# A change to a kernel

A Trainium2 kernel in Tile for eight cores. Each change is traced through the code before it is run; then its result is given, and at the end why.

## The inputs

From the reference program:

~~~python
D_MODEL = 2048
BATCH = 1
SEQ = 256
DEPTH = 2
GRID_W = 64
N_MIXERS = 2
HEAD_DIM = 128
A_HEADS = 16
A_KV_HEADS = 4
ROPE_THETA = 10000.0
A_Q_BLOCK = 128
A_QKV_WIDTH = (A_HEADS + 2 * A_KV_HEADS) * HEAD_DIM
B_GROUPS = ((128, 1), (512, 4), (2048, 16))
B_HEADS_PER_GROUP = 8
B_Q_BLOCK = 64
B_WIDTH = len(B_GROUPS) * B_HEADS_PER_GROUP * HEAD_DIM
B_QKV_WIDTH = 3 * B_WIDTH
REL_BUCKETS = 32
REL_MAX_DISTANCE = 1024
D_FF = 5632
CONV_WIDTH = 3
EPS = 1e-6
NEG_INF = -1e30
N_A_LAYERS = (DEPTH + 1) // 2
N_B_LAYERS = DEPTH // 2
kernel_name = "hybrid_axial_gqa_dilated_convffn_encoder"
_drawn_inputs = setup_float32
def setup_float32(seed: int = 0) -> dict:
    key = jax.random.key(0)
    ks = jax.random.split(key, 16)
    f32 = jnp.float32
    nrm = lambda k, shape, sc: jax.random.normal(k, shape, f32) * sc
    return {
        "x": jax.random.normal(ks[0], (BATCH, SEQ, D_MODEL), f32),
        "a_w_qkv": nrm(ks[1], (N_A_LAYERS, D_MODEL, A_QKV_WIDTH), D_MODEL ** -0.5),
        "a_w_o": nrm(ks[2], (N_A_LAYERS, A_HEADS * HEAD_DIM, D_MODEL), (A_HEADS * HEAD_DIM) ** -0.5),
        "a_q_gain": 1.0 + nrm(ks[3], (N_A_LAYERS, HEAD_DIM), 0.02),
        "a_k_gain": 1.0 + nrm(ks[4], (N_A_LAYERS, HEAD_DIM), 0.02),
        "b_w_qkv": nrm(ks[5], (N_B_LAYERS, D_MODEL, B_QKV_WIDTH), D_MODEL ** -0.5),
        "b_w_o": nrm(ks[6], (N_B_LAYERS, B_WIDTH, D_MODEL), B_WIDTH ** -0.5),
        "rel_bias": nrm(ks[7], (REL_BUCKETS, len(B_GROUPS) * B_HEADS_PER_GROUP), 0.5),
        "mix_norm": 1.0 + nrm(ks[8], (DEPTH, D_MODEL), 0.02),
        "ffn_norm": 1.0 + nrm(ks[9], (DEPTH, D_MODEL), 0.02),
        "w_up": nrm(ks[10], (DEPTH, D_MODEL, 2 * D_FF), D_MODEL ** -0.5),
        "conv_w": nrm(ks[11], (DEPTH, CONV_WIDTH, 2 * D_FF), CONV_WIDTH ** -0.5),
        "conv_b": nrm(ks[12], (DEPTH, 2 * D_FF), 0.01),
        "w_down": nrm(ks[13], (DEPTH, D_FF, D_MODEL), D_FF ** -0.5),
        "final_norm": 1.0 + nrm(ks[14], (D_MODEL,), 0.02),
    }
def setup_float32(seed=0):
    import zlib
    import numpy as np
    out = dict(_drawn_inputs(seed))
    spreads = {}
    factors = {'a_q_gain': 8.0,
     'a_k_gain': 8.0,
     'mix_norm': 8.0,
     'conv_b': 5.507,
     'final_norm': 21.625,
     'ffn_norm': 4.929,
     'rel_bias': 3.565}
    for name, (base, spread) in spreads.items():
        noise = np.random.default_rng([zlib.crc32(name.encode()), seed]).standard_normal(out[name].shape)
        drawn = base * np.exp(spread * noise) if base else spread * noise
        out[name] = __import__('jax').numpy.asarray(drawn.astype(out[name].dtype))
    for name, factor in factors.items():
        out[name] = (out[name] * factor).astype(out[name].dtype)
    return out
def setup_inputs():
    return {k: jnp.asarray(v).astype(jnp.bfloat16) for k, v in setup_float32(0).items()}
~~~

## The kernel

This version passes the check below.

~~~python
import math
import ml_dtypes
import numpy as np
import concourse.bass as bass
from concourse import mybir
BF = mybir.dt.bfloat16
F32 = mybir.dt.float32
F16 = mybir.dt.float16
I32 = mybir.dt.int32
ALU = mybir.AluOpType
ACTF = mybir.ActivationFunctionType
AX = mybir.AxisListType
G8 = [list(range(8))]
ALL = ("core_a", "core_b", "hbm")
EPS = 1e-6
SCALE = 128 ** -0.5
NEG = -1e30
FF = 704
def input_shard_spec():
    return {
        "a_w_o": (None, None, ALL),
        "b_w_o": (None, None, ALL),
        "w_down": (None, ALL, None),
        "ffn_norm": (None, ALL),
        "final_norm": (ALL,),
    }
def _bf(a):
    return np.ascontiguousarray(np.asarray(a, np.float32).astype(ml_dtypes.bfloat16))
def _bucket(rel):
    nb, max_exact = 16, 8
    base = np.where(rel > 0, nb, 0)
    n = np.abs(rel)
    nf = np.maximum(n, 1).astype(np.float32)
    large = max_exact + (
        np.log(nf / np.float32(max_exact)) / np.float32(math.log(1024 / max_exact)) * np.float32(nb - max_exact)
    ).astype(np.int32)
    large = np.minimum(large, nb - 1)
    return base + np.where(n < max_exact, n, large)
def _rope_tables():
    pos = np.arange(256)
    inv = (10000.0 ** (-np.arange(32, dtype=np.float64) / 32)).astype(np.float32)
    rows = (pos // 64).astype(np.float32)[:, None] * inv[None]
    cols = (pos % 64).astype(np.float32)[:, None] * inv[None]
    t = [np.cos(rows), np.cos(cols), -np.sin(rows), -np.sin(cols), np.sin(rows), np.sin(cols)]
    return np.stack(t, axis=1).astype(np.float32)
def kernel(tc, ins, outs):
    nc = tc.nc
    out = outs[0]
    pid = nc.sync.partition_id()
    ident_np = np.eye(128)
    c_ident = nc.inline_tensor(_bf(np.stack([ident_np, ident_np[::-1]], axis=1)), name="c_ident")
    c_identf = nc.inline_tensor(ident_np.astype(np.float32), name="c_identf")
    c_rope = nc.inline_tensor(np.ascontiguousarray(_rope_tables().reshape(2, 128, 6, 32).transpose(1, 0, 2, 3)), name="c_rope")
    delta = np.arange(511) - 255
    oh = np.zeros((32, 512), np.float32)
    oh[_bucket(delta), np.arange(511)] = 1.0
    c_oh = nc.inline_tensor(_bf(oh), name="c_oh")
    mk = np.full((24, 512), NEG, np.float32)
    for g, dil in enumerate((1, 4, 16)):
        ok = (np.abs(delta) <= 64 * dil) & (delta % dil == 0)
        mk[g * 8:(g + 1) * 8, :511][:, ok] = 0.0
    c_mask = nc.inline_tensor(mk, name="c_mask")
    with tc.sbuf_pool(name="const", bufs=1) as cp, tc.sbuf_pool(name="wts", bufs=1) as wp, \
            tc.sbuf_pool(name="big", bufs=1) as bp, tc.sbuf_pool(name="work", bufs=2) as kp, \
            tc.psum_pool(name="ps", bufs=7) as pp, tc.psum_pool(name="pw", bufs=1) as pw, \
            tc.tile_pool(name="dr", bufs=1, space=bass.MemoryType.DRAM) as dp:
        def bank(shape=(128, 512), dt=F32, name="bk"):
            return pp.tile(list(shape), dt, name=name, tag="bk")
        chain = []
        def after(inst, on, why):
            tc.add_manual_dep(inst.ins, on.ins.name, mybir.DependencyInfo(mybir.DependencyClass.Sync, mybir.DependencyReason.DATA), reason=why)
        def load(out_, in_, depth=3):
            d = nc.sync.dma_start(out=out_, in_=in_)
            if len(chain) >= depth:
                after(d, chain[-depth], "pace")
            chain.append(d)
            return d
        gates = {}
        def opens(name, inst):
            for d in gates.pop(name, []):
                after(d, inst, name)
        ordered = tc.manual_schedule(engines={mybir.EngineType.PE, mybir.EngineType.DVE, mybir.EngineType.Activation, mybir.EngineType.SP})
        ordered.__enter__()
        x_sb = [bp.tile([128, 2048], BF, name=f"x_sb{t}", tag=("A", "A2")[t]) for t in range(2)]
        ident = cp.tile([128, 2, 128], BF, name="ident")
        idb = ident[:, 0, :]
        flip = ident[:, 1, :]
        grow0 = cp.tile([16, 128], BF, name="grow0")
        grow = cp.tile([8, 128], BF, name="grow")
        rope = bp.tile([128, 2, 6, 32], F32, name="rope", tag="oy0")
        gqk = cp.tile([128, 2, 128], BF, name="gqk")
        nc.sync.dma_start(out=x_sb[0][:], in_=ins["x"][0, 0:128, :])
        nc.scalar.dma_start(out=ident[:], in_=c_ident[:, :, :])
        nc.scalar.dma_start(out=grow0[:], in_=ins["mix_norm"][0, :].rearrange("(k p) -> k p", p=128))
        nc.scalar.dma_start(out=gqk[:, 0, :], in_=ins["a_q_gain"][0, :].partition_broadcast(128))
        nc.scalar.dma_start(out=gqk[:, 1, :], in_=ins["a_k_gain"][0, :].partition_broadcast(128))
        nc.scalar.dma_start(out=rope[:], in_=c_rope[:, :, :, :])
        identf = cp.tile([128, 128], F32, name="identf")
        nc.scalar.dma_start(out=identf[:], in_=c_identf[:, :])
        wqa = wp.tile([128, 16, 512], BF, name="wqa", tag="wqa")
        aq = ins["a_w_qkv"]
        kv = pid // 2
        for c in range(4):
            rows = slice(c * 512, (c + 1) * 512)
            ks = slice(c * 4, (c + 1) * 4)
            nc.sync.dma_start(out=wqa[:, ks, 0:256], in_=aq[0, rows, bass.ds(pid * 256, 256)].rearrange("(k p) c -> p k c", p=128))
            nc.sync.dma_start(out=wqa[:, ks, 256:384], in_=aq[0, rows, bass.ds(kv * 128 + 2048, 128)].rearrange("(k p) c -> p k c", p=128))
            nc.sync.dma_start(out=wqa[:, ks, 384:512], in_=aq[0, rows, bass.ds(kv * 128 + 2560, 128)].rearrange("(k p) c -> p k c", p=128))
            if c == 0:
                nc.sync.dma_start(out=x_sb[1][:], in_=ins["x"][0, 128:256, :])
        def small(out_, in_):
            nc.sync.dma_start(out=out_, in_=in_)
        xres = cp.tile([128, 2, 256], BF, name="xres")
        small(xres[:], ins["x"][0, :, bass.ds(pid * 256, 256)].rearrange("(t p) c -> p t c", p=128))
        small(grow[0:4, :], ins["ffn_norm"][:, :].rearrange("l (k p) -> (l k) p", p=128))
        small(grow[4:6, :], ins["mix_norm"][1, bass.ds(pid * 256, 256)].rearrange("(k p) -> k p", p=128))
        small(grow[6:8, :], ins["final_norm"][:].rearrange("(k p) -> k p", p=128))
        onesw = bp.tile([128, 512], BF, name="onesw", tag="warm")
        nc.vector.memset(onesw[:], 1.0)
        onesf = cp.tile([128, 128], F32, name="onesf")
        nc.vector.memset(onesf[:], 1.0)
        oneb = cp.tile([128, 1], BF, name="oneb")
        nc.vector.memset(oneb[:], 1.0)
        nhalf = cp.tile([128, 4], F32, name="nhalf")
        nc.vector.memset(nhalf[:], -0.5)
        dummy = cp.tile([128, 1], F32, name="dummy")
        wbank = pw.tile([128, 512], F32, name="wbank")
        def warm(n, cols=512):
            a = onesw[:, 0:128]
            for _ in range(n):
                nc.tensor.matmul(wbank[:, 0:cols], a, onesw[:, 0:cols], start=True, stop=True)
        def preload(func):
            nc.scalar.activation(dummy[:], nhalf[:, 0:1], func)
        idh = cp.tile([128, 128], F16, name="idh")
        nc.vector.tensor_copy(idh[:], idb)
        ssx = cp.tile([128, 2], F32, name="ssx")
        junk = bp.tile([128, 2048], BF, name="junk", tag="hx0")
        xT = [bp.tile([128, 16, 128], BF, name=f"xT{t}", tag=("B", "B2")[t]) for t in range(2)]
        wqs = wqa[:].bitcast(F16)
        gTa = cp.tile([128, 16], F32, name="gTa")
        pq = [bank(), bank()]
        def x_in(t):
            nc.scalar.activation(junk[:], x_sb[t][:], ACTF.Square, accum_out=ssx[:, t:t + 1])
            for gk in range(2):
                pt = bank([128, 8, 128], BF)
                for k in range(8):
                    kb = gk * 8 + k
                    nc.tensor.transpose(pt[:, k, :], x_sb[t][:, kb * 128:(kb + 1) * 128], idb)
                nc.vector.tensor_copy(xT[t][:, gk * 8:(gk + 1) * 8, :], pt[:])
        def qkv_mm(c, t):
            for kb in range(c * 4, c * 4 + 4):
                nc.tensor.matmul(pq[t][:], xT[t][:, kb, :], wqs[:, kb, :], start=kb == 0, stop=kb == 15)
        def fold(c):
            for kb in range(c * 4, c * 4 + 4):
                nc.vector.tensor_scalar(wqs[:, kb, :], wqa[:, kb, :], gTa[:, kb:kb + 1], None, ALU.mult)
        preload(ACTF.Exp)
        x_in(0)
        pg = bank([128, 16], BF)
        nc.tensor.transpose(pg[:], grow0[:], idb[0:16, 0:16])
        nc.vector.tensor_copy(gTa[:], pg[:])
        fold(0)
        qkv_mm(0, 0)
        x_in(1)
        qkv_mm(0, 1)
        cg = bp.tile([128, 2, 3, 128], F32, name="cg", tag="act")
        sg = bp.tile([128, 2, 3, 128], F32, name="sg", tag="qkT")
        for t in range(2):
            for hh in range(3):
                gi = gqk[:, 0 if hh < 2 else 1, :].rearrange("p (a b c) -> p a b c", a=2, b=2)
                cv_ = cg[:, t, hh, :].rearrange("p (a b c) -> p a b c", a=2, b=2)
                sv_ = sg[:, t, hh, :].rearrange("p (a b c) -> p a b c", a=2, b=2)
                for b in range(2):
                    nc.gpsimd.tensor_tensor(cv_[:, :, b, :], rope[:, t, 0:2, :], gi[:, :, b, :], ALU.mult)
                    nc.gpsimd.tensor_tensor(sv_[:, :, b, :], rope[:, t, 2 + 2 * b:4 + 2 * b, :], gi[:, :, 1 - b, :], ALU.mult)
        rstd = cp.tile([128, 2], F32, name="rstd")
        rstd2 = cp.tile([128, 2], F32, name="rstd2")
        fold(1)
        for t in range(2):
            qkv_mm(1, t)
        nc.vector.tensor_scalar(rstd[:], ssx[:], 1.0 / 2048, EPS, ALU.mult, ALU.add)
        nc.vector.reciprocal(rstd2[:], rstd[:])
        nc.vector.tensor_scalar(rstd2[:], rstd2[:], 1.0 / 128, None, ALU.mult)
        nc.gpsimd.tensor_tensor(rstd[:], rstd[:], nhalf[:, 0:2], ALU.pow)
        fold(2)
        for t in range(2):
            qkv_mm(2, t)
        stok = cp.tile([128, 2], F32, name="stok")
        sinv = cp.tile([128, 2], F32, name="sinv")
        sbc = cp.tile([128, 256], F32, name="sbc")
        nc.vector.tensor_scalar(stok[:].bitcast(I32), rstd[:].bitcast(I32), 0x7F800000, None, ALU.bitwise_and)
        nc.vector.reciprocal(sinv[:], stok[:])
        for t in range(2):
            dg0 = kp.tile([128, 128], F32, name="dg")
            nc.vector.tensor_scalar(dg0[:], identf[:], stok[:, t:t + 1], None, ALU.mult)
            pb0 = bank([128, 128], F32)
            nc.tensor.matmul(pb0[:], onesf[:], dg0[:], start=True, stop=True)
            nc.scalar.copy(sbc[:, t * 128:(t + 1) * 128], pb0[:])
        fold(3)
        for t in range(2):
            qkv_mm(3, t)
        woa = [bp.tile([128, 8, 256], BF, name=f"woa{i}", tag=("A", "A2")[i]) for i in range(2)]
        crow = cp.tile([88, 128], BF, name="crow")
        cw = ins["conv_w"].rearrange("l t n -> (l t) n")
        cb = ins["conv_b"]
        aux = bp.tile([32, 2048], BF, name="aux", tag="B")
        oh_sb = aux[:, 0:512]
        ln = aux[0:24, 512:1024]
        mask_sb = aux[0:24, 1024:2048].bitcast(F32)
        rb = cp.tile([32, 24], BF, name="rb")
        smalls = []
        for gv in range(2):
            for lt in range(6):
                smalls.append((crow[gv * 30 + lt * 5:gv * 30 + lt * 5 + 5, :], cw[lt, bass.ds(pid * FF + gv * 5632, 640)].rearrange("(c p) -> c p", p=128)))
            smalls.append((crow[60:66, gv * 64:(gv + 1) * 64], cw[:, bass.ds(pid * FF + gv * 5632 + 640, 64)]))
            for l in range(2):
                smalls.append((crow[66 + gv * 10 + l * 5:71 + gv * 10 + l * 5, :], cb[l, bass.ds(pid * FF + gv * 5632, 640)].rearrange("(c p) -> c p", p=128)))
            smalls.append((crow[86:88, gv * 64:(gv + 1) * 64], cb[:, bass.ds(pid * FF + gv * 5632 + 640, 64)]))
        smalls += [(oh_sb, c_oh[:, :]), (mask_sb, c_mask[:, :]), (rb[:], ins["rel_bias"][:, :])]
        def some_small(n):
            for _ in range(min(n, len(smalls))):
                small(*smalls.pop(0))
        def load_up(l):
            w = wp.tile([128, 16, 2 * FF], BF, name=f"wup{l}", tag="wup")
            w5 = wp.tile([128, 16, 128], BF, name=f"w5{l}", tag="w5")
            for r in range(8):
                for gv in range(2):
                    d = load(w[:, r * 2:(r + 1) * 2, gv * FF:(gv + 1) * FF],
                         ins["w_up"][l, r * 256:(r + 1) * 256, bass.ds(pid * FF + gv * 5632, FF)].rearrange("(k p) c -> p k c", p=128))
                    if l == 0 and r >= 4:
                        gates.setdefault("up0", []).append(d)
                    some_small(2)
            return w, w5
        def load_down(l):
            w = wp.tile([128, 6, 2048], BF, name=f"wdn{l}", tag="wdn")
            for c in range(5):
                for h in range(2):
                    load(w[:, c, h * 1024:(h + 1) * 1024], ins["w_down"][l, c * 128:(c + 1) * 128, h * 1024:(h + 1) * 1024])
            load(w[0:64, 5, :], ins["w_down"][l, 640:704, :])
            return w
        for i in range(2):
            for h in range(2):
                load(woa[i][:, h * 4:h * 4 + 4], ins["a_w_o"][0, i * 1024 + h * 512:i * 1024 + h * 512 + 512].rearrange("(k p) c -> p k c", p=128))
                some_small(2)
        wup0 = load_up(0)
        some_small(99)
        qT = bp.tile([128, 3, 256], F32, name="qTa", tag="qTa")
        va = cp.tile([128, 2, 128], F16, name="va")
        cs = cp.tile([128, 2, 3], F32, name="cs")
        scq = cp.tile([128, 2, 2], F32, name="scq")
        nscq = cp.tile([128, 2, 2], F32, name="nscq")
        rq = [kp.tile([128, 3, 128], F32, name="t1", tag="wa") for _ in range(2)]
        rt = [kp.tile([128, 3, 128], F32, name="t2", tag="wb") for _ in range(2)]
        ptq = [bank([128, 3, 128], F32) for _ in range(2)]
        def head_ssq(t):
            for hh in (2, 0, 1):
                nc.scalar.activation(junk[:, hh * 128:(hh + 1) * 128], pq[t][:, hh * 128:(hh + 1) * 128], ACTF.Square, accum_out=cs[:, t, hh:hh + 1])
        def rope_mul(t, h0, h1):
            n = h1 - h0
            qk = pq[t][:, h0 * 128:h1 * 128]
            nc.vector.tensor_tensor(rq[t][:, h0:h1], qk.rearrange("p (h d) -> p h d", h=n), cg[:, t, h0:h1], ALU.mult)
            t2v = rt[t][:, h0:h1].rearrange("p h (a b c) -> p (h a) b c", a=2, b=2)
            qv = qk.rearrange("p (x b c) -> p x b c", x=2 * n, b=2)
            sgv = sg[:, t, h0:h1].rearrange("p h (a b c) -> p (h a) b c", a=2, b=2)
            for b in range(2):
                nc.vector.tensor_tensor(t2v[:, :, b, :], qv[:, :, 1 - b, :], sgv[:, :, b, :], ALU.mult)
        def rope_add(t, h0, h1):
            nc.vector.tensor_tensor(rq[t][:, h0:h1], rq[t][:, h0:h1], rt[t][:, h0:h1], ALU.add)
        def head_rstd(t):
            nc.vector.tensor_scalar(cs[:, t], cs[:, t], rstd2[:, t:t + 1], EPS, ALU.mult, ALU.add)
            nc.gpsimd.tensor_tensor(cs[:, t], cs[:, t], nhalf[:, 0:3], ALU.pow)
        def k_out(t):
            kk = kp.tile([128, 128], F32, name="kk", tag="dg")
            nc.vector.tensor_scalar(kk[:], rq[t][:, 2, :], cs[:, t, 2:3], rstd[:, t:t + 1], ALU.mult, ALU.mult)
            nc.tensor.transpose(ptq[t][:, 2, :], kk[:], identf[:])
            nc.scalar.copy(qT[:, 2, t * 128:(t + 1) * 128], ptq[t][:, 2])
        def q_out(t):
            for hh in range(2):
                nc.tensor.transpose(ptq[t][:, hh, :], rq[t][:, hh, :], identf[:])
            nc.scalar.copy(qT[:, 0:2, t * 128:(t + 1) * 128], ptq[t][:, 0:2])
        hres = cp.tile([128, 2, 256], F32, name="hres")
        gT = cp.tile([128, 8], F32, name="gT")
        head_ssq(0)
        rope_mul(0, 0, 3)
        head_rstd(0)
        rope_add(0, 0, 3)
        head_ssq(1)
        rope_mul(1, 2, 3)
        head_rstd(1)
        rope_add(1, 2, 3)
        prx = [bank([128, 2, 128], BF) for _ in range(2)]
        for t in range(2):
            for j in range(2):
                nc.tensor.transpose(prx[t][:, j, :], xres[:, t, j * 128:(j + 1) * 128], idb)
        pg = bank([128, 8], BF)
        nc.tensor.transpose(pg[:], grow[:], idb[0:8, 0:8])
        warm(2)
        q_out(0)
        warm(4)
        k_out(0)
        k_out(1)
        for t in range(2):
            nc.scalar.copy(hres[:, :, t * 128:(t + 1) * 128], prx[t][:])
            nc.scalar.activation(va[:, t, :], pq[t][:, 384:512], ACTF.Copy, scale=rstd[:, t:t + 1])
        rope_mul(1, 0, 2)
        rope_add(1, 0, 2)
        for t in range(2):
            nc.vector.tensor_scalar(scq[:, t], cs[:, t, 0:2], rstd[:, t:t + 1], SCALE, ALU.mult, ALU.mult)
        nc.vector.tensor_scalar(nscq[:], scq[:], -1.0, None, ALU.mult)
        def allgather(dst, src, stream):
            with tc.collective(replica_groups=G8, shared_outs=[dst], sems=1, stream=stream) as cc:
                (recv,) = cc.sems
                inc = cc.remote_dma_broadcast_einops(dst, src, remote_sem=recv, repeat="R p f -> S p R f")
                cc.wait_inc(recv, inc, acquire=[dst])
        def alltoall(dst, src, stream):
            with tc.collective(replica_groups=G8, shared_outs=[dst], sems=1, stream=stream) as cc:
                (recv,) = cc.sems
                inc = cc.remote_dma_broadcast_einops(dst, src, remote_sem=recv, rearrange="R p (S f) -> S p R f")
                cc.wait_inc(recv, inc, acquire=[dst])
        psc = [[bank([128, 256], F32) for _ in range(2)] for _ in range(2)]
        pA = [kp.tile([128, 2, 256], F16, name="pA", tag="wa") for _ in range(2)]
        mxA = cp.tile([128, 2, 2], F32, name="mxA")
        lsA = cp.tile([128, 2, 2], F32, name="lsA")
        pTA = [kp.tile([128, 2, 2, 128], F16, name="pT", tag="wb") for _ in range(2)]
        def a_max(t, hh):
            m = mxA[:, t, hh:hh + 1]
            nc.vector.tensor_reduce(m, psc[t][hh][:], AX.X, ALU.max)
            nc.vector.tensor_tensor(m, m, nscq[:, t, hh:hh + 1], ALU.mult)
            nc.scalar.activation(pA[t][:, hh, :], psc[t][hh][:], ACTF.Exp, bias=m, scale=scq[:, t, hh:hh + 1], accum_out=lsA[:, t, hh:hh + 1])
        def a_norm(t, hh):
            nc.vector.reciprocal(lsA[:, t, hh:hh + 1], lsA[:, t, hh:hh + 1])
            nc.vector.tensor_scalar(pA[t][:, hh, :], pA[t][:, hh, :], lsA[:, t, hh:hh + 1], None, ALU.mult)
        oall = [None, None]
        def a_tail(t):
            pt = bank([128, 2, 2, 128], F16)
            for kb in range(2):
                for hh in range(2):
                    nc.tensor.transpose(pt[:, kb, hh, :], pA[t][:, hh, kb * 128:(kb + 1) * 128], idh[:])
            nc.vector.tensor_copy(pTA[t][:, 0], pt[:, 0])
            nc.scalar.copy(pTA[t][:, 1], pt[:, 1])
            po = bank([128, 256], F32)
            for kb in range(2):
                nc.tensor.matmul(po[:], va[:, kb, :], pTA[t][:, kb].rearrange("p h q -> p (h q)"), start=kb == 0, stop=kb == 1)
            osend = kp.tile([128, 256], F16, name="osend", tag="wc")
            nc.vector.tensor_copy(osend[:], po[:])
            orecv = bp.tile([128, 8, 256], F16, name=f"oall{t}", tag=f"oy{t}")
            allgather(orecv[:], osend[:], f"s{t}")
            oall[t] = orecv
        def a_scores(t):
            for hh in range(2):
                nc.tensor.matmul(psc[t][hh][:], qT[:, hh, t * 128:(t + 1) * 128], qT[:, 2, :], start=True, stop=True)
        a_scores(0)
        a_max(0, 0)
        a_max(0, 1)
        q_out(1)
        a_scores(1)
        nc.vector.tensor_copy(gT[:], pg[:])
        a_norm(0, 0)
        a_max(1, 0)
        a_norm(0, 1)
        warm(3)
        a_tail(0)
        a_max(1, 1)
        a_norm(1, 0)
        a_norm(1, 1)
        warm(3)
        a_tail(1)
        warm(5)
        preload(ACTF.Silu)
        def wo_mm(w, xall, nper, t, kb_of):
            ph = [bank([128, 128], F32) for _ in range(2)]
            for j in range(2):
                n = 0
                for r in range(8):
                    for m in range(nper):
                        nc.tensor.matmul(ph[j][:], w(kb_of(r, m))[:, j * 128:(j + 1) * 128], xall[:, r, m * 128:(m + 1) * 128],
                                         start=n == 0, stop=n == 8 * nper - 1)
                        n += 1
            return ph
        def wo_stage(w, xall, nper, t, kb_of, gain_col, stream, hd):
            ph = wo_mm(w, xall, nper, t, kb_of)
            msg = kp.tile([128, 258], F16, name="msg", tag="msgj0")
            sq = kp.tile([128, 2, 128], BF, name="sq", tag="sqj0")
            ts = slice(t * 128, (t + 1) * 128)
            for j in range(2):
                nc.vector.tensor_tensor(hres[:, j, ts], ph[j][:], hres[:, j, ts], ALU.add)
                nc.scalar.activation(sq[:, j, :], hres[:, j, ts], ACTF.Square)
                nc.vector.scalar_tensor_tensor(msg[:, j * 128:(j + 1) * 128], hres[:, j, ts], gT[:, gain_col + j:gain_col + j + 1], sbc[:, ts], ALU.mult, ALU.mult)
            pss = bank([128, 1], F32)
            for j in range(2):
                mm = nc.tensor.matmul(pss[:], sq[:, j, :], oneb[:], start=j == 0, stop=j == 1)
            opens("up0", mm)
            nc.scalar.copy(msg[:, 256:258].bitcast(F32), pss[:])
            recv = bp.tile([128, 8, 258], F16, name=f"hx{t}", tag=f"hx{t}")
            allgather(recv[:].bitcast(F32), msg[:].bitcast(F32), stream)
            hd.append(recv)
        def rstd_row(recv_ssq, dst_row, t):
            nc.vector.tensor_reduce(dst_row, recv_ssq, AX.X, ALU.add)
            nc.vector.tensor_scalar(dst_row, dst_row, 1.0 / 2048, EPS, ALU.mult, ALU.add)
            nc.gpsimd.tensor_tensor(dst_row, dst_row, nhalf[:, 0:1], ALU.pow)
            nc.vector.tensor_tensor(dst_row, dst_row, sinv[:, t:t + 1], ALU.mult)
        def rstd_diag(dst_row):
            dg = kp.tile([128, 128], F32, name="dg")
            nc.vector.tensor_scalar(dg[:], identf[:], dst_row, None, ALU.mult)
            return dg
        def rstd_bc(dg, dst_col):
            pb = bank([128, 128], F32)
            nc.tensor.matmul(pb[:], onesf[:], dg[:], start=True, stop=True)
            nc.scalar.copy(dst_col, pb[:])
        def ssq_view(recv, off):
            return recv[:, :, off:off + 2].bitcast(F32).rearrange("p r o -> p (r o)")
        def up_stage(l, hx, w, mid=None):
            rrow = kp.tile([128, 2], F32, name="rrow")
            rbc = kp.tile([128, 256], F32, name="rbc")
            pu = [bank([128, 2, 256], F32) for _ in range(6)]
            def lhs(i, gv, kb):
                if i < 5:
                    return w[0][:, kb, gv * FF + i * 128:gv * FF + (i + 1) * 128]
                return w[1][:, kb, :]
            act = bp.tile([128, 6, 256], F16, name=f"act{l}", tag="act")
            nc.gpsimd.memset(act[64:128, 5, :], 0.0)
            for r in range(8):
                for gv in range(2):
                    nc.vector.tensor_copy(w[1][:, 2 * r:2 * r + 2, gv * 64:(gv + 1) * 64], w[0][:, 2 * r:2 * r + 2, gv * FF + 640:gv * FF + 704])
                if r == 7:
                    rstd_row(ssq_view(hx[1], 256), rrow[:, 1:2], 1)
                    dgs.append(rstd_diag(rrow[:, 1:2]))
                for i in range(6):
                    for gv in range(2 if i < 5 else 1):
                        for j in range(2):
                            mm = nc.tensor.matmul(pu[i][:, gv, 0:128], lhs(i, gv, 2 * r + j), hx[0][:, r, j * 128:(j + 1) * 128],
                                                  start=r == 0 and j == 0 and gv == 0, stop=r == 7 and j == 1, skip_group_check=True)
                if r == 1:
                    rstd_row(ssq_view(hx[0], 256), rrow[:, 0:1], 0)
                    dgs = [rstd_diag(rrow[:, 0:1])]
            rstd_bc(dgs[0], rbc[:, 0:128])
            if mid is not None:
                mid()
            order = (5, 0, 1, 2, 3, 4)
            st = {}
            def wcol(i, gv, tap):
                if i < 5:
                    col = gv * 30 + l * 15 + tap * 5 + i if tap < 3 else 66 + gv * 10 + l * 5 + i
                else:
                    col = 60 + l * 3 + tap if tap < 3 else 86 + l
                return cvT[:, col:col + 1]
            def conv1(i):
                for gv in range(2 if i < 5 else 1):
                    us = kp.tile([128, 256], F32, name=f"us{gv}")
                    nc.vector.tensor_tensor(us[:], pu[i][:, gv, :], rbc[:], ALU.mult)
                    c = kp.tile([128, 256], F32, name=f"cv{gv}", bufs=3)
                    bias = wcol(i, gv, 3) if i == 5 else 0.0
                    nc.scalar.activation(c[:], us[:], ACTF.Identity, bias=bias, scale=wcol(i, gv, 1))
                    d = None
                    if i in (0, 1, 2, 3):
                        d = kp.tile([128, 256], F32, name=f"cd{gv}", tag=("wa", "wb")[gv])
                        nc.scalar.activation(d[:], us[:], ACTF.Identity, scale=wcol(i, gv, 2))
                    st[i, gv] = (us, c, d)
            def conv2(i):
                for gv in range(2 if i < 5 else 1):
                    us, c, d = st[i, gv]
                    nc.vector.scalar_tensor_tensor(c[:, 1:256], us[:, 0:255], wcol(i, gv, 0), c[:, 1:256], ALU.mult, ALU.add)
                    if d is not None:
                        nc.gpsimd.tensor_tensor(c[:, 0:255], c[:, 0:255], d[:, 1:256], ALU.add)
                    else:
                        nc.vector.scalar_tensor_tensor(c[:, 0:255], us[:, 1:256], wcol(i, gv, 2), c[:, 0:255], ALU.mult, ALU.add)
            def silu(i):
                c = st[i, 0][1]
                if i < 5:
                    nc.scalar.activation(c[:], c[:], ACTF.Silu, bias=wcol(i, 0, 3))
                else:
                    nc.scalar.activation(c[0:64, :], c[0:64, :], ACTF.Silu)
                    vl = kp.tile([128, 256], F32, name="vl", tag="wc")
                    nc.scalar.copy(vl[0:64, :], c[64:128, :])
                    st[i, 1] = vl
            def glu(i):
                c = st[i, 0][1]
                if i < 5:
                    nc.vector.scalar_tensor_tensor(act[:, i, :], st[i, 1][1][:], wcol(i, 1, 3), c[:], ALU.add, ALU.mult)
                else:
                    nc.vector.tensor_tensor(act[0:64, 5, :], c[0:64, :], st[i, 1][0:64, :], ALU.mult)
            for n, i in enumerate(order):
                for gv in range(2 if i < 5 else 1):
                    for r in range(8):
                        for j in range(2):
                            nc.tensor.matmul(pu[i][:, gv, 128:256], lhs(i, gv, 2 * r + j), hx[1][:, r, j * 128:(j + 1) * 128],
                                             start=False, stop=r == 7 and j == 1, skip_group_check=True)
                    if n == 0 and gv == 0:
                        rstd_bc(dgs[1], rbc[:, 128:256])
                if n > 1:
                    silu(order[n - 2])
                conv1(i)
                if n > 1:
                    glu(order[n - 2])
                if n > 0:
                    conv2(order[n - 1])
            silu(order[4])
            conv2(order[5])
            glu(order[4])
            silu(order[5])
            glu(order[5])
            return act
        def down_mm(j, act, w, pd, cs_):
            for c in cs_:
                for s_ in range(8):
                    nc.tensor.matmul(pd[s_ // 2][:, s_ % 2, :], w[:, c, s_ * 256 + j * 128:s_ * 256 + (j + 1) * 128], act[:, c, :],
                                     start=c == 5 and s_ % 2 == 0, stop=c == 4, skip_group_check=True)
        def down_send(l, j, pd):
            snd = bp.tile([128, 8, 256], F16, name=f"snd{l}{j}", tag="B" if j == 0 else "B2")
            for s2 in range(4):
                if s2 % 2 == 0:
                    nc.scalar.copy(snd[:, 2 * s2:2 * s2 + 2, :], pd[s2][:])
                else:
                    nc.vector.tensor_copy(snd[:, 2 * s2:2 * s2 + 2, :], pd[s2][:])
            rcv = bp.tile([128, 8, 256], F16, name=f"rcv{l}{j}", tag="A" if j == 0 else "A2")
            alltoall(rcv[:], snd[:].rearrange("p s f -> p (s f)"), f"s{j}")
            return rcv
        def down_reduce(j, rcv, gain_col):
            pr = bank([128, 256], F32)
            for r in range(8):
                nc.tensor.matmul(pr[:], idh[:], rcv[:, r, :], start=r == 0, stop=r == 7)
            nc.vector.tensor_tensor(hres[:, j, :], pr[:], hres[:, j, :], ALU.add)
            msg = kp.tile([128, 260], F16, name=f"msgj{j}")
            sq = kp.tile([128, 256], BF, name=f"sqj{j}")
            nc.scalar.activation(sq[:], hres[:, j, :], ACTF.Square)
            nc.vector.scalar_tensor_tensor(msg[:, 0:256], hres[:, j, :], gT[:, gain_col + j:gain_col + j + 1], sbc[:], ALU.mult, ALU.mult)
            return msg, sq
        def ssq_mm(sqs):
            pss = bank([128, 2], F32)
            for t in range(2):
                for j in range(2):
                    nc.tensor.matmul(pss[:, t:t + 1], sqs[j][:, t * 128:(t + 1) * 128], oneb[:], start=j == 0, stop=j == 1)
            return pss
        hx = []
        for t in range(2):
            wo_stage(lambda kb: woa[kb // 8][:, kb % 8], oall[t], 2, t, lambda r, m: 2 * r + m, 0, f"s{t + 2}", hx)
        cvT = cp.tile([128, 88], F32, name="cvT")
        lines = dp.tile([24, 512], BF, name="lines")
        def mid0():
            pc = bank([128, 88], BF)
            nc.tensor.transpose(pc[:], crow[:], idb[0:88, 0:88])
            nc.vector.tensor_copy(cvT[:], pc[:])
            pl = bank([24, 512], F32)
            nc.tensor.matmul(pl[:], rb[:], oh_sb, start=True, stop=True)
            nc.vector.tensor_tensor(ln, pl[:], mask_sb, ALU.add)
            small(lines[:], ln)
        wdn = load_down(0)
        nc.gpsimd.memset(wdn[64:128, 5, :], 0.0)
        act = up_stage(0, hx, wup0, mid0)
        wqb = wp.tile([128, 16, 9, 128], BF, name="wqb", tag="wqb")
        wqv = wqb[:].rearrange("p (r j) n c -> p r j n c", j=2)
        for j in range(2):
            for j9 in (0, 1, 3, 4, 6, 7, 2, 5, 8):
                src = ins["b_w_qkv"][0, :, bass.ds(pid * 128 + j9 * 1024, 128)].rearrange("(r j p) c -> p r j c", j=2, p=128)
                for h in range(2):
                    load(wqv[:, h * 4:h * 4 + 4, j, j9, :], src[:, h * 4:h * 4 + 4, j, :], depth=4)
        mflip = cp.tile([128, 3, 384], BF, name="mflip")
        for g in range(3):
            base_ap = lines[bass.ds(pid + g * 8, 1), 0:384]
            small(mflip[:, g, :], bass.AP(base_ap.tensor, base_ap.offset, [[1, 128], [1, 384]], dep_tracking_offset=0))
        wob = wp.tile([128, 24, 256], BF, name="wob", tag="wqa")
        for c in range(4):
            d = load(wob[:, c * 6:(c + 1) * 6], ins["b_w_o"][0, c * 768:(c + 1) * 768].rearrange("(k p) c -> p k c", p=128))
            gates.setdefault("qkv1", []).append(d)
        preload(ACTF.Exp)
        wup1 = load_up(1)
        pd = [bank([128, 2, 256], F32) for _ in range(4)]
        down_mm(0, act, wdn, pd, (5, 0, 1, 2, 3, 4))
        rcv0 = down_send(0, 0, pd)
        pd = [bank([128, 2, 256], F32) for _ in range(4)]
        down_mm(1, act, wdn, pd, (5, 0, 1, 2))
        msg0, sq0 = down_reduce(0, rcv0, 4)
        hj = [bp.tile([128, 8, 256], F16, name="hj0", tag="hx0"), bp.tile([128, 8, 260], F16, name="hj1", tag="hx1")]
        allgather(hj[0][:].bitcast(F32), msg0[:, 0:256].bitcast(F32), "s2")
        down_mm(1, act, wdn, pd, (3, 4))
        rcv1 = down_send(0, 1, pd)
        wdn = load_down(1)
        pqk = [bank([128, 2, 256], F32) for _ in range(3)]
        pv = [bank([128, 384], F32) for _ in range(2)]
        def qk_mm(j, g, c):
            for r in range(8):
                mm = nc.tensor.matmul(pqk[g][:, c, :], wqb[:, 2 * r + j, 3 * g + c, :], hj[j][:, r, 0:256],
                                 start=j == 0 and c == 0 and r == 0, stop=j == 1 and r == 7, skip_group_check=True)
                if j == 1:
                    opens("qkv1", mm)
        def v_mm(j, t):
            for r in range(8):
                nc.tensor.matmul(pv[t][:].rearrange("p (g d) -> p g d", g=3), hj[j][:, r, t * 128:(t + 1) * 128],
                                 wqb[:, 2 * r + j, :, :].rearrange("p (g c) d -> p g c d", c=3)[:, :, 2, :],
                                 start=j == 0 and r == 0, stop=j == 1 and r == 7)
        qk_mm(0, 0, 0)
        qk_mm(0, 0, 1)
        msg1, sq1 = down_reduce(1, rcv1, 4)
        qk_mm(0, 1, 0)
        pss = ssq_mm((sq0, sq1))
        nc.vector.tensor_copy(msg1[:, 256:260].bitcast(F32), pss[:])
        allgather(hj[1][:].bitcast(F32), msg1[:].bitcast(F32), "s3")
        qk_mm(0, 1, 1)
        qk_mm(0, 2, 0)
        qk_mm(0, 2, 1)
        v_mm(0, 0)
        v_mm(0, 1)
        rrow = kp.tile([128, 2], F32, name="rrow")
        rbc = kp.tile([128, 256], F32, name="rbc")
        sv = hj[1][:, :, 256:260].bitcast(F32)
        dgs = []
        for t in range(2):
            rstd_row(sv[:, :, t], rrow[:, t:t + 1], t)
            dgs.append(rstd_diag(rrow[:, t:t + 1]))
        qk_mm(1, 0, 0)
        qk_mm(1, 0, 1)
        for t in range(2):
            rstd_bc(dgs[t], rbc[:, t * 128:(t + 1) * 128])
        rbq = kp.tile([128, 256], F32, name="rbq", tag="cv0", bufs=3)
        nc.vector.tensor_scalar(rbq[:], rbc[:], SCALE, None, ALU.mult)
        qkT = bp.tile([128, 3, 2, 256], F16, name="qkT", tag="qkT")
        vb = bp.tile([128, 2, 3, 128], F16, name="vb", tag="qTa")
        def qk_out(g):
            nc.vector.tensor_tensor(qkT[:, g, 0, :], pqk[g][:, 0, :], rbq[:], ALU.mult)
            nc.vector.tensor_tensor(qkT[:, g, 1, :], pqk[g][:, 1, :], rbc[:], ALU.mult)
        qk_out(0)
        for g in range(1, 3):
            qk_mm(1, g, 0)
            qk_mm(1, g, 1)
            qk_out(g)
        psA = [None, None]
        psB = [None, None]
        pB = [kp.tile([128, 3, 256], F16, name="pB", tag="wa") for _ in range(2)]
        lsB = [None, None]
        def b_scores(t):
            psA[t] = bank([128, 2, 256], F32)
            psB[t] = bank([128, 256], F32)
            for g in range(3):
                dst = psA[t][:, g, :] if g < 2 else psB[t][:]
                nc.tensor.matmul(dst, qkT[:, g, 0, t * 128:(t + 1) * 128], qkT[:, g, 1, :], start=True, stop=False)
                nc.tensor.matmul(dst, flip, mflip[:, g, 128 - 128 * t:384 - 128 * t], start=False, stop=True)
        def b_max(t):
            mx3 = kp.tile([128, 2], F32, name="mx3")
            nc.vector.tensor_reduce(mx3[:, 0:1], psA[t][:], AX.XY, ALU.max)
            nc.vector.tensor_reduce(mx3[:, 1:2], psB[t][:], AX.X, ALU.max)
            mx = kp.tile([128, 1], F32, name="mxB")
            nc.vector.tensor_reduce(mx[:], mx3[:], AX.X, ALU.max)
            nc.vector.tensor_scalar(mx[:], mx[:], -1.0, None, ALU.mult)
            lsB[t] = kp.tile([128, 2], F32, name="lsB")
            nc.scalar.activation(pB[t][:, 0:2, :], psA[t][:], ACTF.Exp, bias=mx[:], accum_out=lsB[t][:, 0:1])
            nc.scalar.activation(pB[t][:, 2, :], psB[t][:], ACTF.Exp, bias=mx[:], accum_out=lsB[t][:, 1:2])
        def b_norm(t):
            l1 = kp.tile([128, 1], F32, name="l1")
            nc.vector.tensor_tensor(l1[:], lsB[t][:, 0:1], lsB[t][:, 1:2], ALU.add)
            nc.vector.reciprocal(l1[:], l1[:])
            nc.vector.tensor_scalar(pB[t][:], pB[t][:], l1[:], None, ALU.mult)
        yall = [None, None]
        def b_tail(t):
            pt = bank([128, 3, 2, 128], F16)
            pT = kp.tile([128, 3, 2, 128], F16, name="pTB", tag="wb")
            for g in range(3):
                for kb in range(2):
                    nc.tensor.transpose(pt[:, g, kb, :], pB[t][:, g, kb * 128:(kb + 1) * 128], idh[:])
            nc.vector.tensor_copy(pT[:, 0:2], pt[:, 0:2])
            nc.scalar.copy(pT[:, 2], pt[:, 2])
            po = bank([128, 3, 128], F32)
            for g in range(3):
                for kb in range(2):
                    nc.tensor.matmul(po[:, g, :], vb[:, kb, g, :], pT[:, g, kb, :], start=kb == 0, stop=kb == 1)
            ysend = kp.tile([128, 384], F16, name="ysend", tag="wc")
            nc.vector.tensor_copy(ysend[:], po[:].rearrange("p g q -> p (g q)"))
            yall[t] = bp.tile([128, 8, 384], F16, name=f"yall{t}", tag=f"oy{t}")
            allgather(yall[t][:], ysend[:], f"s{t}")
        for t in range(2):
            v_mm(1, t)
            nc.scalar.activation(vb[:, t].rearrange("p g d -> p (g d)"), pv[t][:], ACTF.Copy, scale=rrow[:, t:t + 1])
            b_scores(t)
            b_max(t)
            if t == 0:
                b_norm(0)
        b_tail(0)
        b_norm(1)
        b_tail(1)
        preload(ACTF.Silu)
        hx = []
        for t in range(2):
            wo_stage(lambda kb: wob[:, kb], yall[t], 3, t, lambda r, m: m * 8 + r, 2, f"s{t + 2}", hx)
        nc.gpsimd.memset(wdn[64:128, 5, :], 0.0)
        act = up_stage(1, hx, wup1)
        def fdown_mm(t, pd, cs_):
            for c in cs_:
                for s_ in range(8):
                    for j in range(2):
                        nc.tensor.matmul(pd[s_ // 2][:, s_ % 2, j, :], wdn[:, c, s_ * 256 + j * 128:s_ * 256 + (j + 1) * 128], act[:, c, t * 128:(t + 1) * 128],
                                         start=c == 5 and s_ % 2 == 0 and j == 0, stop=c == 4, skip_group_check=True)
        def fsend(t, pd):
            snd = bp.tile([128, 8, 256], F16, name=f"fsnd{t}", tag=("B", "B2")[t])
            for s2 in range(4):
                src = pd[s2][:].rearrange("p s j f -> p s (j f)")
                if s2 % 2 == 0:
                    nc.scalar.copy(snd[:, 2 * s2:2 * s2 + 2, :], src)
                else:
                    nc.vector.tensor_copy(snd[:, 2 * s2:2 * s2 + 2, :], src)
            rcv = bp.tile([128, 8, 256], F16, name=f"frcv{t}", tag=("A", "A2")[t])
            alltoall(rcv[:], snd[:].rearrange("p s f -> p (s f)"), f"s{t}")
            return rcv
        def freduce(t, rcv):
            pr = bank([128, 2, 128], F32)
            ts = slice(t * 128, (t + 1) * 128)
            for r in range(8):
                nc.tensor.matmul(pr[:].rearrange("p j f -> p (j f)"), idh[:], rcv[:, r, :], start=r == 0, stop=r == 7)
            msg = kp.tile([128, 2, 128], F16, name="msgf", tag="msgj0")
            sq = kp.tile([128, 2, 128], BF, name="sqf", tag="sqj0")
            for j in range(2):
                nc.vector.tensor_tensor(hres[:, j, ts], pr[:, j, :], hres[:, j, ts], ALU.add)
                nc.scalar.activation(sq[:, j, :], hres[:, j, ts], ACTF.Square)
                nc.vector.scalar_tensor_tensor(msg[:, j, :], hres[:, j, ts], gT[:, 6 + j:7 + j], sbc[:, ts], ALU.mult, ALU.mult)
            fin = kp.tile([128, 258], F16, name="fin", tag="wc")
            pf = bank([128, 2, 128], F16)
            for j in range(2):
                nc.tensor.transpose(pf[:, j, :], msg[:, j, :], idh[:])
            pss = bank([128, 1], F32)
            for j in range(2):
                nc.tensor.matmul(pss[:], sq[:, j, :], oneb[:], start=j == 0, stop=j == 1)
            nc.vector.tensor_copy(fin[:, 0:256], pf[:].rearrange("p j f -> p (j f)"))
            nc.scalar.copy(fin[:, 256:258].bitcast(F32), pss[:])
            frecv = bp.tile([128, 8, 258], F16, name=f"frecv{t}", tag=f"hx{t}")
            allgather(frecv[:].bitcast(F32), fin[:].bitcast(F32), f"s{t + 2}")
            return frecv
        def fout(t, frecv):
            fr = kp.tile([128, 1], F32, name="fr")
            rstd_row(ssq_view(frecv, 256), fr[:], t)
            osb = bp.tile([128, 2048], BF, name=f"osb{t}", tag=("oy0", "oy1")[t])
            nc.vector.tensor_scalar(osb[:].rearrange("p (r f) -> p r f", r=8), frecv[:, :, 0:256], fr[:], None, ALU.mult)
            nc.sync.dma_start(out=out[0, t * 128:(t + 1) * 128, :], in_=osb[:])
        pd = [bank([128, 2, 2, 128], F32) for _ in range(4)]
        fdown_mm(0, pd, (5, 0, 1, 2, 3, 4))
        rcv0 = fsend(0, pd)
        pd = [bank([128, 2, 2, 128], F32) for _ in range(4)]
        fdown_mm(1, pd, (5, 0, 1, 2))
        fr0 = freduce(0, rcv0)
        fdown_mm(1, pd, (3, 4))
        rcv1 = fsend(1, pd)
        fout(0, fr0)
        fr1 = freduce(1, rcv1)
        fout(1, fr1)
        ordered.__exit__(None, None, None)
~~~

## The check

Each version is built for the chip and then run in the instruction-level simulator with its race detector on. The run must end, and the outputs must be finite and agree with the reference within bounds. A version can fail by a data race, a semaphore race, a deadlock, NaN or inf, wrong values, a read of memory that it has not written, or a refusal by the build. The simulator fills memory that was never written with NaN and refuses most reads of bytes that still belong to an earlier tile. Tile gives a tile its slot at its first write; tiles of one tag take their slots in the order in which the code first writes them, while other ready work may be reordered; a deadlock over slots is found when the kernel is built.

## Change 1, to the kernel above

~~~diff
--- before.py
+++ after.py
@@ -154,11 +154,13 @@
             for kb in range(c * 4, c * 4 + 4):
                 nc.vector.tensor_scalar(wqs[:, kb, :], wqa[:, kb, :], gTa[:, kb:kb + 1], None, ALU.mult)
         preload(ACTF.Exp)
+        warm(8)
         x_in(0)
         pg = bank([128, 16], BF)
         nc.tensor.transpose(pg[:], grow0[:], idb[0:16, 0:16])
         nc.vector.tensor_copy(gTa[:], pg[:])
         fold(0)
+        warm(5)
         qkv_mm(0, 0)
         x_in(1)
         qkv_mm(0, 1)
@@ -251,8 +253,8 @@
         rq = [kp.tile([128, 3, 128], F32, name="t1", tag="wa") for _ in range(2)]
         rt = [kp.tile([128, 3, 128], F32, name="t2", tag="wb") for _ in range(2)]
         ptq = [bank([128, 3, 128], F32) for _ in range(2)]
-        def head_ssq(t):
-            for hh in (2, 0, 1):
+        def head_ssq(t, heads):
+            for hh in heads:
                 nc.scalar.activation(junk[:, hh * 128:(hh + 1) * 128], pq[t][:, hh * 128:(hh + 1) * 128], ACTF.Square, accum_out=cs[:, t, hh:hh + 1])
         def rope_mul(t, h0, h1):
             n = h1 - h0
@@ -265,9 +267,11 @@
                 nc.vector.tensor_tensor(t2v[:, :, b, :], qv[:, :, 1 - b, :], sgv[:, :, b, :], ALU.mult)
         def rope_add(t, h0, h1):
             nc.vector.tensor_tensor(rq[t][:, h0:h1], rq[t][:, h0:h1], rt[t][:, h0:h1], ALU.add)
-        def head_rstd(t):
-            nc.vector.tensor_scalar(cs[:, t], cs[:, t], rstd2[:, t:t + 1], EPS, ALU.mult, ALU.add)
-            nc.gpsimd.tensor_tensor(cs[:, t], cs[:, t], nhalf[:, 0:3], ALU.pow)
+        def head_rstd(h0, h1):
+            c = cs[:, :, h0:h1]
+            nc.vector.tensor_tensor(c, c, rstd2[:].unsqueeze(2).to_broadcast([128, 2, h1 - h0]), ALU.mult)
+            nc.vector.tensor_scalar(c, c, EPS, None, ALU.add)
+            nc.gpsimd.tensor_tensor(c, c, nhalf[:].rearrange("p (t h) -> p t h", t=2)[:, :, 0:h1 - h0], ALU.pow)
         def k_out(t):
             kk = kp.tile([128, 128], F32, name="kk", tag="dg")
             nc.vector.tensor_scalar(kk[:], rq[t][:, 2, :], cs[:, t, 2:3], rstd[:, t:t + 1], ALU.mult, ALU.mult)
@@ -279,32 +283,32 @@
             nc.scalar.copy(qT[:, 0:2, t * 128:(t + 1) * 128], ptq[t][:, 0:2])
         hres = cp.tile([128, 2, 256], F32, name="hres")
         gT = cp.tile([128, 8], F32, name="gT")
-        head_ssq(0)
+        prx = bank([128, 520], BF)
+        prv = prx[:, 0:512].rearrange("p (j t f) -> p j t f", j=2, t=2)
+        for t in range(2):
+            for j in range(2):
+                nc.tensor.transpose(prv[:, j, t, :], xres[:, t, j * 128:(j + 1) * 128], idb)
+        nc.tensor.transpose(prx[:, 512:520], grow[:], idb[0:8, 0:8])
+        head_ssq(0, (2,))
         rope_mul(0, 0, 3)
-        head_rstd(0)
+        head_ssq(1, (2,))
+        head_rstd(2, 3)
         rope_add(0, 0, 3)
-        head_ssq(1)
+        warm(3)
+        q_out(0)
         rope_mul(1, 2, 3)
-        head_rstd(1)
         rope_add(1, 2, 3)
-        prx = [bank([128, 2, 128], BF) for _ in range(2)]
-        for t in range(2):
-            for j in range(2):
-                nc.tensor.transpose(prx[t][:, j, :], xres[:, t, j * 128:(j + 1) * 128], idb)
-        pg = bank([128, 8], BF)
-        nc.tensor.transpose(pg[:], grow[:], idb[0:8, 0:8])
+        head_ssq(0, (0, 1))
+        head_ssq(1, (0, 1))
         warm(2)
-        q_out(0)
-        warm(4)
         k_out(0)
         k_out(1)
-        for t in range(2):
-            nc.scalar.copy(hres[:, :, t * 128:(t + 1) * 128], prx[t][:])
-            nc.scalar.activation(va[:, t, :], pq[t][:, 384:512], ACTF.Copy, scale=rstd[:, t:t + 1])
+        nc.scalar.copy(hres[:], prx[:, 0:512].rearrange("p (j n) -> p j n", j=2))
+        nc.scalar.copy(gT[:], prx[:, 512:520])
+        head_rstd(0, 2)
         rope_mul(1, 0, 2)
         rope_add(1, 0, 2)
-        for t in range(2):
-            nc.vector.tensor_scalar(scq[:, t], cs[:, t, 0:2], rstd[:, t:t + 1], SCALE, ALU.mult, ALU.mult)
+        nc.vector.scalar_tensor_tensor(scq[:], cs[:, :, 0:2], SCALE, rstd[:].unsqueeze(2).to_broadcast([128, 2, 2]), ALU.mult, ALU.mult)
         nc.vector.tensor_scalar(nscq[:], scq[:], -1.0, None, ALU.mult)
         def allgather(dst, src, stream):
             with tc.collective(replica_groups=G8, shared_outs=[dst], sems=1, stream=stream) as cc:
@@ -316,7 +320,7 @@
                 (recv,) = cc.sems
                 inc = cc.remote_dma_broadcast_einops(dst, src, remote_sem=recv, rearrange="R p (S f) -> S p R f")
                 cc.wait_inc(recv, inc, acquire=[dst])
-        psc = [[bank([128, 256], F32) for _ in range(2)] for _ in range(2)]
+        psc = [None, None]
         pA = [kp.tile([128, 2, 256], F16, name="pA", tag="wa") for _ in range(2)]
         mxA = cp.tile([128, 2, 2], F32, name="mxA")
         lsA = cp.tile([128, 2, 2], F32, name="lsA")
@@ -346,26 +350,27 @@
             allgather(orecv[:], osend[:], f"s{t}")
             oall[t] = orecv
         def a_scores(t):
+            psc[t] = [bank([128, 256], F32) for _ in range(2)]
             for hh in range(2):
                 nc.tensor.matmul(psc[t][hh][:], qT[:, hh, t * 128:(t + 1) * 128], qT[:, 2, :], start=True, stop=True)
         a_scores(0)
+        q_out(1)
         a_max(0, 0)
         a_max(0, 1)
-        q_out(1)
         a_scores(1)
-        nc.vector.tensor_copy(gT[:], pg[:])
+        for t in range(2):
+            nc.scalar.activation(va[:, t, :], pq[t][:, 384:512], ACTF.Copy, scale=rstd[:, t:t + 1])
         a_norm(0, 0)
+        a_norm(0, 1)
+        warm(2)
+        a_tail(0)
         a_max(1, 0)
-        a_norm(0, 1)
-        warm(3)
-        a_tail(0)
         a_max(1, 1)
         a_norm(1, 0)
         a_norm(1, 1)
-        warm(3)
-        a_tail(1)
-        warm(5)
-        preload(ACTF.Silu)
+        hx = []
+        def wo_a(t):
+            wo_stage(lambda kb: woa[kb // 8][:, kb % 8], oall[t], 2, t, lambda r, m: 2 * r + m, 0, f"s{t + 2}", hx)
         def wo_mm(w, xall, nper, t, kb_of):
             ph = [bank([128, 128], F32) for _ in range(2)]
             for j in range(2):
@@ -530,9 +535,11 @@
                 for j in range(2):
                     nc.tensor.matmul(pss[:, t:t + 1], sqs[j][:, t * 128:(t + 1) * 128], oneb[:], start=j == 0, stop=j == 1)
             return pss
-        hx = []
-        for t in range(2):
-            wo_stage(lambda kb: woa[kb // 8][:, kb % 8], oall[t], 2, t, lambda r, m: 2 * r + m, 0, f"s{t + 2}", hx)
+        warm(6)
+        wo_a(0)
+        a_tail(1)
+        preload(ACTF.Silu)
+        wo_a(1)
         cvT = cp.tile([128, 88], F32, name="cvT")
         lines = dp.tile([24, 512], BF, name="lines")
         def mid0():
~~~

### Trace

1. The hunks in order:
- `warm(8)` before `x_in(0)` and `warm(5)` before `qkv_mm(0, 0)`: PE writes to `wbank`.
- `head_ssq(t, heads)`: a head list; writes `junk` and `cs`.
- `head_rstd(h0, h1)`: both token tiles at once, on `cs[:, :, h0:h1]`, with broadcast `rstd2` and a reshaped `nhalf`.
- The q/k/v block: one `prx` bank [128, 520] BF replaces two `prx` banks and `pg`; `hres` and `gT` come from ACT copies; the `va` copies leave; `scq` becomes one operation.
- `psc` is allocated inside `a_scores` (tag "bk").
- `q_out(1)`, the `va` copies, `a_tail(0)` and `a_max(1, *)` are reordered.
- `wo_a` is defined; `wo_a(0)` now runs before `a_tail(1)`, which changes the order of streams s1 and s2.

2. Warm matmuls. They read `onesw`, whose memset `nc.vector.memset(onesw[:], 1.0)` stands earlier and is tracked. `wbank` is the only tile of pool `pw`, so no "bk" slot is taken. Nobody reads it. Closed.

3. `prx` layout. 520 BF elements are 1040 bytes, inside one 2 KiB bank. `prv[:, j, t, :]` starts at j*256 + t*128: 0, 128, 256, 384. The copy reads `"p (j n) -> p j n"`, so hres[j, t*128+f] comes from j*256 + t*128 + f, the transpose of `xres[:, t, j*128:...]`. This matches the removed pair of copies. The gains sit at 512:520, byte 1024; `grow` [8,128] transposed gives [128,8]. The Trainium skill's PSUM page says a 2-byte transpose writes pairs as one 4-byte word; every run here has even length (128 or 8) and starts on a 4-byte boundary, so each element lands in place. Bits cleared by later transposes in the bank do no harm, since data is kept and nothing accumulates. `xres` and `grow` are loaded by `small` on SP before the paced and gated loads, so the earlier transposes wait only on those DMAs.

4. Does `head_rstd` read `cs` before it is written? Call (2, 3) follows `head_ssq(0, (2,))` and `head_ssq(1, (2,))`, which write cs[:, 0, 2] and cs[:, 1, 2]. Call (0, 2) follows `(0, 1)` for both t. All six columns are written before use. Shapes: `c` is [128,2,1] then [128,2,2]; `rstd2[:].unsqueeze(2)` is broadcast to the same shape; `nhalf` [128,4] viewed as [128,2,2] and cut to 1 or 2 columns is all -0.5. Value: (ssq*rstd2 + EPS)^-0.5, as before. Mult and add run on DVE and pow on GpSimd, all in SBUF; each GpSimd core reads only its own partitions.

5. `scq`. `scalar_tensor_tensor(scq, cs, SCALE, rstd broadcast, mult, mult)` follows the argument order of the other calls and gives cs*SCALE*rstd for each t and head. `cs[:, :, 0:2]` has row stride 3 and `scq` stride 2; both are [128,2,2]. It stands after `head_rstd(0, 2)`, and `a_max` follows it. `k_out` reads column 2, which `head_rstd(2, 3)` finished and `head_rstd(0, 2)` leaves alone.

6. Slots of "bk", 7 in all, by first write. After the QKV work `pq` holds 2. Then `prx` makes 3; `q_out(0)` writes `ptq[0]`, 4; `k_out(1)` writes `ptq[1]`, 5; `a_scores(0)` adds 2, making 7. No release is needed yet. `a_scores(1)` needs 2: `prx` ends with the ACT copies to `hres` and `gT`, and `ptq[0]` with the copy in `k_out(0)`; all precede on ACT. `ptq[1]` ends with `q_out(1)`. So 6 are held: pq 2, psc 4. Does the pending `va` read of `pq` close a cycle? `a_tail(0)` takes `pt` in the free slot, then `po`, after the exps free `psc[0]` and the `va` copies free `pq`. ACT order is q_out copy, exp(0,0), exp(0,1), va(0), va(1); none waits on `a_tail(0)`. No cycle. `wo_a(0)` takes `ph` 2 and `pss` 1 with at most `psc[1]` held plus `po` draining: at most 6.

7. SBUF tags of two buffers. "wa": rq0, rq1, pA0, pA1. pA0 is first written at exp(0,0), after `q_out(0)` and `k_out(0)` in the code; pA1 at exp(1,0), after `q_out(1)`. "wb": rt0, rt1, pT0, pT1; the last reader of rt1 is `rope_add(1, 0, 2)`, before `a_tail`. "wc": osend0 then osend1. "dg": the kk tiles follow dg0, whose matmuls are done earlier. Every successor waits on an earlier instruction.

8. `q_out(1)` and its neighbours. `ptq[1][:, 0:2]` is written after `k_out(1)` used column 2; PE and ACT on that bank are serialised by the tracked same-bank dependency. `q_out(1)` reads `rq[1][:, 0:2]` after `rope_add(1, 0, 2)`. `a_scores(0)` needs all of `qT[:, 2, :]`, and both `k_out` calls precede it. `va` for both t is written before the `po` matmuls of `a_tail(0)`, which read `va[:, kb, :]` for kb 0 and 1.

9. `wo_a(0)` ahead of `a_tail(1)`. Could the cores block each other? `wo_mm` waits for `oall[0]`, which needs every core's s0 send; each core issues it in `a_tail(0)`, with nothing of s1 in front. Then s2, s1, s3 follow in the same order on all cores. On PE the transposes of `a_tail(1)` wait behind `wo_mm`, and `wo_mm` needs nothing from them. DVE reaches the `hres` add after `a_norm(1, 1)`, which depends only on exp(1,*), placed earlier on ACT.

10. Gate "up0". The SP loads with r >= 4 wait on the last `pss` matmul of the first `wo_stage`. Behind them in SP stand leftover `smalls` (crow, aux, rb), read first in `mid0`. `woa` loads stand in front of `load_up(0)`. `wo_a(0)` therefore needs nothing queued behind the gate. The first `opens` is still the t = 0 call.

11. Landing buffers. `hx0` follows `junk`, last written in `head_ssq(1, (0, 1))`, before `a_max`. `oall0` follows `rope` in "oy0", whose readers are the GpSimd products. `oall1` is the first tile of "oy1". Each gather is still inside `tc.collective` with `shared_outs` and its own `recv`, and waits with `acquire=[dst]`.

12. Python names. `wo_a` refers to `wo_stage`, `woa`, `hx` at call time; both calls come after the definitions. `hx = []` is rebound only after `up_stage(0, ...)`. `hx` gains t = 0 then t = 1. `psc[t] = [...]` fills a list item, so `a_max` sees it. `gT` is filled by ACT before `wo_stage` reads columns 0 and 1. `warm(6)` touches `wbank` only.

13. Weighing: nothing found is a fault. The riskiest new access is the PE order `wo_a(0)` before `a_tail(1)` together with the tight count of 7 banks at `a_scores(0)`. It is closed by `allgather(orecv[:], osend[:], f"s{t}")` already issued in `a_tail(0)`, and by the `prx` and `ptq[0]` copies on ACT standing before `a_scores(1)`. The forecast is a pass.

Verdict before the run: it passes the check (chance of passing: 88 in 100).

### Result

The version passed the check.

## Why change 1 passed

A near version deadlocked:

~~~text
concourse.bass_interp.DeadlockException: Deadlock detected!
Tile bk_439 (needed by I-449, InstMatmult from kernel.py::352) is waiting for a slot of tag 'bk' (without tag= or offset=, a tile's tag is its name) of pool 'ps' (bufs=7); all of that tag's slots are held by bk_169, bk_170, bk_385, bk_388, bk_389, bk_394, bk_438.
Tile act1_1789 (needed by I-1790, InstMemset from kernel.py::425) is waiting for a slot of tag 'act' of pool 'big' (bufs=1); all of that tag's slots are held by act0_652.
If the tiles on a line above must be live at the same time, raise bufs= for their tag or give some of them another tag.
[cut]
~~~

From that version to this one:

~~~diff
--- before.py
+++ after.py
@@ -284,10 +284,10 @@
         hres = cp.tile([128, 2, 256], F32, name="hres")
         gT = cp.tile([128, 8], F32, name="gT")
-        prx = [bank([128, 2, 128], BF) for _ in range(2)]
+        prx = bank([128, 520], BF)
+        prv = prx[:, 0:512].rearrange("p (j t f) -> p j t f", j=2, t=2)
         for t in range(2):
             for j in range(2):
-                nc.tensor.transpose(prx[t][:, j, :], xres[:, t, j * 128:(j + 1) * 128], idb)
-        pg = bank([128, 8], BF)
-        nc.tensor.transpose(pg[:], grow[:], idb[0:8, 0:8])
+                nc.tensor.transpose(prv[:, j, t, :], xres[:, t, j * 128:(j + 1) * 128], idb)
+        nc.tensor.transpose(prx[:, 512:520], grow[:], idb[0:8, 0:8])
         head_ssq(0, (2,))
         rope_mul(0, 0, 3)
@@ -304,4 +304,6 @@
         k_out(0)
         k_out(1)
+        nc.scalar.copy(hres[:], prx[:, 0:512].rearrange("p (j n) -> p j n", j=2))
+        nc.scalar.copy(gT[:], prx[:, 512:520])
         head_rstd(0, 2)
         rope_mul(1, 0, 2)
@@ -319,5 +321,5 @@
                 inc = cc.remote_dma_broadcast_einops(dst, src, remote_sem=recv, rearrange="R p (S f) -> S p R f")
                 cc.wait_inc(recv, inc, acquire=[dst])
-        psc = [[bank([128, 256], F32) for _ in range(2)] for _ in range(2)]
+        psc = [None, None]
         pA = [kp.tile([128, 2, 256], F16, name="pA", tag="wa") for _ in range(2)]
         mxA = cp.tile([128, 2, 2], F32, name="mxA")
@@ -349,4 +351,5 @@
             oall[t] = orecv
         def a_scores(t):
+            psc[t] = [bank([128, 256], F32) for _ in range(2)]
             for hh in range(2):
                 nc.tensor.matmul(psc[t][hh][:], qT[:, hh, t * 128:(t + 1) * 128], qT[:, 2, :], start=True, stop=True)
@@ -364,9 +367,6 @@
         a_max(1, 0)
         a_max(1, 1)
-        nc.vector.tensor_copy(gT[:], pg[:])
         a_norm(1, 0)
         a_norm(1, 1)
-        nc.scalar.copy(hres[:, :, 0:128], prx[0][:])
-        nc.scalar.copy(hres[:, :, 128:256], prx[1][:])
         hx = []
         def wo_a(t):
~~~

It turns on the seven slots of tag `bk`, whose count reaches seven at `a_scores(0)`. When `a_scores(0)` runs, the live banks are `pq` (2), `ptq[1]`, and at most `prx` and `ptq[0]`. With the two `psc[0]` banks that makes at most 7. `prx` is released by `nc.scalar.copy(hres[:], prx[:, 0:512]...)` and `nc.scalar.copy(gT[:], prx[:, 512:520])`, and `ptq[0]` by the copy in `k_out(0)`. None of these needs a score, so `a_scores(1)` gets its two slots.

The near version kept two `prx` banks and a separate `pg`, and read them only after `a_max(1, 1)`. By allocation order the seven holders are likely `pq` (bk_169, bk_170), `ptq[1]` (bk_385), the two `prx` (bk_388, bk_389), `pg` (bk_394) and `psc[0][0]` (bk_438). bk_439, likely `psc[0][1]`, then waits. The copies that would free three slots follow `a_max(1, 1)`, which needs later scores; `q_out(1)`, which ends `ptq[1]`, and the `va` copies, which end `pq`, also come after `a_scores(0)`. The act1 line is likely fallout.

The deciding rule, from the check text, is that a slot is taken at first write. Moving the `psc` allocation therefore matters little; the single bank and its early copies decide.

On a chip. No chip run of this version is shown, and a pass in the simulator leaves that open.

The trace in hindsight. Step 6 decided it: it counted 7 at `a_scores(0)`, then 6 after `a_scores(1)`, and named the copies that release `prx` and `ptq[0]`. Recounted, both hold. Step 10 is false in "Behind them in SP stand leftover `smalls`": the list has 20 + 3 = 23 entries, the four `woa` loads pop 8, and the eight calls for r = 0 to 3 pop the other 15, so none stands behind a load with r >= 4. Its conclusion about `wo_a(0)` is unaffected. The pass also settles, for the simulator, the stream order s0, s2, s1, s3 of step 9. No step rested on left-out lines.

To carry over. When transposes into PSUM are moved ahead of code that takes more banks of the same tag, count the live banks at each first write and, where the count would pass the tag's slots, check that enough releases stand before, and do not depend on, the instruction that needs the slot.
